# Final norm and output tail: joint rsqrt for both token tiles, output tiles allocated together, stores split over two DMA queues

A Trainium2 kernel in Tile, reviewed for correctness before it was run.

## The reference

~~~python
import math
import jax
import jax.numpy as jnp
from jax import lax
import numpy as np
D_MODEL = 1024
BATCH = 1
SEQ = 512
DEPTH = 2
N_MIXERS = 2
N_POOL_LAYERS = (DEPTH + 1) // 2
N_ATTN_LAYERS = DEPTH // 2
POOL_WINDOWS = (2, 4, 8, 16)
N_POOL_GROUPS = len(POOL_WINDOWS)
POOL_GC = D_MODEL // N_POOL_GROUPS
HEAD_DIM = 64
N_HEADS = D_MODEL // HEAD_DIM
N_KV_HEADS = 4
N_GROUPS = N_HEADS // N_KV_HEADS
WINDOW = 128
BLOCK = 128
QKV_DIM = (N_HEADS + 2 * N_KV_HEADS) * HEAD_DIM
D_FF = 2816
CONV_W = 3
RMS_EPS = 1e-6
kernel_name = "hybrid_pool_swa_sink_alibi_convffn"
def rms_norm(x, g):
    xf = x.astype(jnp.float32)
    y = xf * lax.rsqrt(jnp.mean(xf * xf, axis=-1, keepdims=True) + RMS_EPS)
    return (y * g.astype(jnp.float32)).astype(x.dtype)
def alibi_slopes(n_heads):
    h = jnp.arange(1, n_heads + 1, dtype=jnp.float32)
    return jnp.exp2(-8.0 / n_heads * h)
def pool_mixer(h, w, b, scale):
    B, S, D = h.shape
    hf = h.astype(jnp.float32)
    csum = jnp.cumsum(hf, axis=1)
    t1 = jnp.arange(1, S + 1)
    outs = []
    for gi, win in enumerate(POOL_WINDOWS):
        sl = slice(gi * POOL_GC, (gi + 1) * POOL_GC)
        c = csum[..., sl]
        lo = jnp.pad(c, ((0, 0), (win, 0), (0, 0)))[:, :S]
        count = jnp.minimum(t1, win).astype(jnp.float32)
        mean = (c - lo) / count[None, :, None]
        outs.append(mean - hf[..., sl])
    p = jnp.stack(outs, axis=2).astype(h.dtype)
    y = jnp.einsum('bsgc,gcd->bsgd', p, w) + b
    return y.reshape(B, S, D) * scale
def swa_sink_attention(h, w_qkv, b_qkv, sinks, w_o):
    B, S, _ = h.shape
    nb = S // BLOCK
    qkv = h @ w_qkv + b_qkv
    q = qkv[..., :N_HEADS * HEAD_DIM].reshape(B, nb, BLOCK, N_KV_HEADS, N_GROUPS, HEAD_DIM)
    k = qkv[..., N_HEADS * HEAD_DIM:(N_HEADS + N_KV_HEADS) * HEAD_DIM].reshape(B, S, N_KV_HEADS, HEAD_DIM)
    v = qkv[..., (N_HEADS + N_KV_HEADS) * HEAD_DIM:].reshape(B, S, N_KV_HEADS, HEAD_DIM)
    def band(t):
        tp = jnp.pad(t, ((0, 0), (BLOCK, 0), (0, 0), (0, 0)))[:, :S]
        prev = tp.reshape(B, nb, BLOCK, N_KV_HEADS, HEAD_DIM)
        cur = t.reshape(B, nb, BLOCK, N_KV_HEADS, HEAD_DIM)
        return jnp.concatenate([prev, cur], axis=2)
    kb, vb = band(k), band(v)
    scores = jnp.einsum('bnqkgd,bnskd->bnkgqs', q, kb).astype(jnp.float32) * (HEAD_DIM ** -0.5)
    qi = jnp.arange(BLOCK)[:, None]
    kj = jnp.arange(2 * BLOCK)[None, :]
    dist = qi + BLOCK - kj
    key_pos = jnp.arange(nb)[:, None] * BLOCK - BLOCK + jnp.arange(2 * BLOCK)[None, :]
    mask = ((dist >= 0) & (dist < WINDOW))[None] & (key_pos >= 0)[:, None, :]
    slopes = alibi_slopes(N_HEADS).reshape(N_KV_HEADS, N_GROUPS)
    bias = -slopes[:, :, None, None] * dist.astype(jnp.float32)[None, None]
    scores = jnp.where(mask[None, :, None, None], scores + bias, -jnp.inf)
    sink = sinks.astype(jnp.float32).reshape(N_KV_HEADS, N_GROUPS)[None, None, :, :, None, None]
    m = jnp.maximum(jnp.max(scores, axis=-1, keepdims=True), sink)
    p = jnp.exp(scores - m)
    denom = jnp.sum(p, axis=-1, keepdims=True) + jnp.exp(sink - m)
    probs = (p / denom).astype(v.dtype)
    o = jnp.einsum('bnkgqs,bnskd->bnqkgd', probs, vb).reshape(B, S, N_HEADS * HEAD_DIM)
    return o @ w_o
def conv_glu_ffn(h, w_in, conv_w, conv_b, w_out):
    u = h @ w_in
    c = lax.conv_general_dilated(
        u, conv_w[:, None, :].astype(u.dtype), window_strides=(1,),
        padding=[(CONV_W - 1, 0)], dimension_numbers=('NWC', 'WIO', 'NWC'),
        feature_group_count=2 * D_FF) + conv_b
    a, g = c[..., :D_FF], c[..., D_FF:]
    return (a * jax.nn.silu(g)) @ w_out
def setup_inputs(seed: int = 0) -> dict:
    key = jax.random.key(seed)
    ks = jax.random.split(key, 16)
    f32 = jnp.float32
    nrm = lambda k, shape, s: jax.random.normal(k, shape, f32) * s
    return {
        "x": nrm(ks[0], (BATCH, SEQ, D_MODEL), 1.0),
        "pool_w": nrm(ks[1], (N_POOL_LAYERS, N_POOL_GROUPS, POOL_GC, POOL_GC), POOL_GC ** -0.5),
        "pool_b": nrm(ks[2], (N_POOL_LAYERS, N_POOL_GROUPS, POOL_GC), 0.02),
        "pool_scale": 1.0 + nrm(ks[3], (N_POOL_LAYERS, D_MODEL), 0.05),
        "attn_w_qkv": nrm(ks[4], (N_ATTN_LAYERS, D_MODEL, QKV_DIM), D_MODEL ** -0.5),
        "attn_b_qkv": nrm(ks[5], (N_ATTN_LAYERS, QKV_DIM), 0.02),
        "attn_sinks": nrm(ks[6], (N_ATTN_LAYERS, N_HEADS), 0.5),
        "attn_w_o": nrm(ks[7], (N_ATTN_LAYERS, N_HEADS * HEAD_DIM, D_MODEL), (N_HEADS * HEAD_DIM) ** -0.5),
        "norm_mix": 1.0 + nrm(ks[8], (DEPTH, D_MODEL), 0.05),
        "norm_ffn": 1.0 + nrm(ks[9], (DEPTH, D_MODEL), 0.05),
        "ffn_w_in": nrm(ks[10], (DEPTH, D_MODEL, 2 * D_FF), D_MODEL ** -0.5),
        "ffn_conv_w": nrm(ks[11], (DEPTH, CONV_W, 2 * D_FF), CONV_W ** -0.5),
        "ffn_conv_b": nrm(ks[12], (DEPTH, 2 * D_FF), 0.02),
        "ffn_w_out": nrm(ks[13], (DEPTH, D_FF, D_MODEL), D_FF ** -0.5),
        "norm_f": 1.0 + nrm(ks[14], (D_MODEL,), 0.05),
    }
def reference(x, pool_w, pool_b, pool_scale, attn_w_qkv, attn_b_qkv, attn_sinks, attn_w_o,
              norm_mix, norm_ffn, ffn_w_in, ffn_conv_w, ffn_conv_b, ffn_w_out, norm_f):
    h = x
    for i in range(DEPTH):
        hn = rms_norm(h, norm_mix[i])
        j = i // N_MIXERS
        if i % N_MIXERS == 0:
            mix = pool_mixer(hn, pool_w[j], pool_b[j], pool_scale[j])
        else:
            mix = swa_sink_attention(hn, attn_w_qkv[j], attn_b_qkv[j], attn_sinks[j], attn_w_o[j])
        h = h + mix
        hn = rms_norm(h, norm_ffn[i])
        h = h + conv_glu_ffn(hn, ffn_w_in[i], ffn_conv_w[i], ffn_conv_b[i], ffn_w_out[i])
    return rms_norm(h, norm_f)
_drawn_inputs = setup_inputs
def setup_inputs(seed=0):
    import zlib
    import numpy as np
    out = dict(_drawn_inputs(seed))
    spreads = {}
    factors = {'pool_b': 2.841, 'attn_b_qkv': 4.116, 'attn_sinks': 3.635, 'ffn_conv_b': 3.384}
    for name, (base, spread) in spreads.items():
        noise = np.random.default_rng([zlib.crc32(name.encode()), seed]).standard_normal(out[name].shape)
        drawn = base * np.exp(spread * noise) if base else spread * noise
        out[name] = jnp.asarray(drawn.astype(out[name].dtype))
    for name, factor in factors.items():
        out[name] = (out[name] * factor).astype(out[name].dtype)
    return out
~~~

## The kernel before

This version passed the check below.

~~~python
from contextlib import ExitStack
import concourse.bass as bass
import concourse.tile as tile
from concourse import mybir
from concourse._compat import with_exitstack
from concourse.masks import make_identity
F32 = mybir.dt.float32
F32R = mybir.dt.float32r
I32 = mybir.dt.int32
AF = mybir.ActivationFunctionType
ALU = mybir.AluOpType
AX = mybir.AxisListType
P = 128
D = 1024
S = 512
NC = D // P
NT = S // P
WINDOWS = (2, 4, 8, 16)
BW = P + 16
FF = 2816
NF = FF // P
NFH = NF // 2
HD = 64
NH = 16
NKV = 4
EPS = 1e-6
MASKED = -1.0e32
V_PB = 0
V_PS = V_PB + NC
V_NM = V_PS + NC
V_NFF = V_NM + 2 * NC
V_NFIN = V_NFF + 2 * NC
V_BQKV = V_NFIN + NC
V_CW = V_BQKV + 12
V_CB = V_CW + 2 * 3 * 2 * NF
V_BV = V_CB + 2 * 2 * NF
V_SINK = V_BV + 256
NV = V_SINK + NH
@with_exitstack
def trunk(ctx: ExitStack, tc: tile.TileContext, x_tok, x_t, vecs, w_pool, w_kq, w_v, w_o, w_in, w_out, out_a, out_b):
    nc = tc.nc
    V, A, G, T = nc.vector, nc.scalar, nc.gpsimd, nc.tensor
    PSUM = bass.MemoryType.PSUM
    cst = ctx.enter_context(tc.tile_pool(name="cst", bufs=1))
    wp = ctx.enter_context(tc.tile_pool(name="wp", bufs=4))
    xp = ctx.enter_context(tc.tile_pool(name="xp", bufs=NC))
    sm = ctx.enter_context(tc.tile_pool(name="sm", bufs=2))
    def small(pool, n, words, dt=F32, **kw):
        return pool.tile([P, words], dt, **kw)[:, :n]
    pp = ctx.enter_context(tc.tile_pool(name="pp", bufs=1, space=PSUM))
    banks = [pp.tile([P, S], F32, name=f"bank{i}") for i in range(8)]
    rings = {}
    def bank(tag):
        rings[tag].append(rings[tag].pop(0))
        return banks[rings[tag][-1]]
    def mm3(ps, w, x, start, stop, **kw):
        (wh, wl), (xh, xl) = w, x
        T.matmul(ps, lhsT=wh, rhs=xh, start=start, stop=False, **kw)
        T.matmul(ps, lhsT=wh, rhs=xl, start=False, stop=False, **kw)
        T.matmul(ps, lhsT=wl, rhs=xh, start=False, stop=stop, **kw)
    def fetch(src, n, name):
        raw = wp.tile([P, 1024], F32, tag="raw", name=f"{name}_raw", bufs=3)
        nc.sync.dma_start(raw[:, :n], src)
        return raw
    def weights(src, n, name, eng=None, raw=None):
        raw = raw or fetch(src, n, name)
        h = wp.tile([P, 1024], F32R, tag="wh", name=f"{name}_h")
        l = wp.tile([P, 1024], F32R, tag="wl", name=f"{name}_l")
        A.activation(h[:, :n], raw[:, :n], AF.Copy)
        (eng or V).tensor_tensor(l[:, :n], raw[:, :n], h[:, :n].bitcast(F32), ALU.subtract)
        return h, l
    def part(w, k, m=P):
        return tuple(t[:, k * m : (k + 1) * m] for t in w)
    def in_weights(layer, j, s, eng=None, raw=None):
        return weights(w_in[layer, j, s], D, f"wi{layer}_{j}_{s}", eng, raw)
    def out_weights(layer, half, m):
        w = [
            weights(w_out[layer, half, m, :, a * P : b * P], (b - a) * P, f"wo{layer}_{half}_{m}_{a}")
            for a, b in ((0, 6), (6, NFH))
        ]
        return [part(w[k // 6], k % 6) for k in range(NFH)]
    def kept_weights(layer, half, m):
        res = []
        for a in range(0, NFH, 4):
            n = (min(a + 4, NFH) - a) * P
            raw = fetch(w_out[layer, half, m, :, a * P : a * P + n], n, f"wk{m}_{a}")
            h = xp.tile([P, S], F32R, tag="xh", name=f"wk{m}_{a}_h")
            l = xp.tile([P, S], F32R, tag="xl", name=f"wk{m}_{a}_l")
            A.activation(h[:, :n], raw[:, :n], AF.Copy)
            V.tensor_tensor(l[:, :n], raw[:, :n], h[:, :n].bitcast(F32), ALU.subtract)
            res += [part((h, l), k) for k in range(n // P)]
        return res
    eps = small(cst, 1, 32, name="eps")
    V.memset(eps, EPS)
    def load_root(x, name):
        A.activation(small(sm, 1, 32, tag="root", name=name), x, AF.Sqrt)
    load_root(eps, "root0")
    first = tc.tile_pool(name="first", bufs=1)
    fst = first.__enter__()
    xt = fst.tile([P, NT, D], F32, name="xt")
    for i in range(NT):
        nc.sync.dma_start(xt[:, i, :], x_tok[i * P : (i + 1) * P, :])
    vec = small(cst, NV, -(-NV // 64) * 64, name="vec")
    wpool_raw = [fst.tile([P, 1024], F32, name=f"wpool{g}_raw") for g in range(2)]
    for g in range(2):
        nc.sync.dma_start(wpool_raw[g], w_pool[:, g * 1024 : (g + 1) * 1024])
    nc.sync.dma_start(vec, vecs)
    h = [xp.tile([P, S], F32, tag="h", name=f"h{c}") for c in range(NC)]
    def col(i):
        return vec[:, i : i + 1]
    ident = cst.tile([P, P], F32, name="ident")
    make_identity(nc, ident)
    rc = small(fst, 16, 64, name="rc")
    for t in range(15):
        G.memset(rc[:, t : t + 1], 1.0 / (t + 1))
    band = fst.tile([P, 8, BW], F32, name="band")
    for edge in (True, False):
        for g, w in enumerate(WINDOWS):
            b = band[:, 4 * edge + g, :]
            G.memset(b, 1.0 / w)
            G.affine_select(b, b, [[1, BW]], ALU.is_ge, 0.0, base=0, channel_multiplier=-1)
            G.affine_select(b, b, [[-1, BW]], ALU.is_ge, 0.0, base=w - 1, channel_multiplier=1)
            G.affine_select(b, b, [[1, BW]], ALU.not_equal, 1.0 / w - 1.0, base=0, channel_multiplier=-1)
            if edge:
                f = b[:, : w - 1]
                G.affine_select(f, rc[:, : w - 1], [[1, w - 1]], ALU.is_ge, 0.0, base=0, channel_multiplier=-1)
                G.tensor_tensor(f, f, ident[:, : w - 1], ALU.subtract)
    ones = cst.tile([P, P], F32, name="ones")
    G.memset(ones, 1.0)
    def rsqrt_mean(dst, ssq, n, root=False):
        def tmp(k, dt=F32):
            return small(sm, n, 16, dt, tag=f"rs_{k}", name=f"rs_{k}", bufs=4)
        v = tmp("v")
        y = tmp("y")
        if root:
            A.activation(y, ssq, AF.Sqrt, bias=eps, scale=1.0 / D)
            V.tensor_scalar(v, ssq, -0.5 / D, -0.5 * EPS, ALU.mult, ALU.add)
            V.reciprocal(y, y)
        else:
            V.tensor_scalar(v, ssq, 1.0 / D, EPS, ALU.mult, ALU.add)
            sh = tmp("i", I32)
            V.tensor_scalar(sh, v.bitcast(I32), 1, None, ALU.logical_shift_right)
            V.tensor_scalar(y.bitcast(I32), sh, -1.0, float(0x5F3759DF), ALU.mult, ALU.add)
            V.tensor_scalar(v, v, -0.5, None, ALU.mult)
        t = tmp("t")
        steps = 1 if root else 3
        for it in range(steps):
            z = dst if it == steps - 1 else y
            if n == 1:
                V.scalar_tensor_tensor(t, y, y, v, ALU.mult, ALU.mult)
            else:
                V.tensor_tensor(t, y, y, ALU.mult)
                V.tensor_tensor(t, t, v, ALU.mult)
            V.scalar_tensor_tensor(z, t, 1.5, y, ALU.add, ALU.mult)
    class Norm:
        def __init__(self, name):
            self.name = name
            self.acc = None
        def square(self, c, lo, hi):
            sq = sm.tile([P, S], F32, tag="sq", name=f"{self.name}_sq{c}_{lo}")
            A.activation(sq[:, lo:hi], h[c][:, lo:hi], AF.Square)
            return sq
        def add(self, c, lo=0, hi=S, eng=G):
            if self.acc is None:
                self.acc = sm.tile([P, S], F32, tag="sqa", name=f"{self.name}_acc", bufs=1)
                A.activation(self.acc[:, lo:hi], h[c][:, lo:hi], AF.Square)
                return
            sq = self.square(c, lo, hi)
            eng.tensor_tensor(self.acc[:, lo:hi], self.acc[:, lo:hi], sq[:, lo:hi], ALU.add)
        def stats(self, ps, tiles=range(NT)):
            n = len(tiles)
            for i, j in enumerate(tiles):
                T.matmul(ps[:, 2 * i : 2 * i + 2], lhsT=self.acc[:, j * P : (j + 1) * P], rhs=ones[:, :2], start=True, stop=True)
            r = small(sm, NT, 32, tag="r", name=f"{self.name}_r")
            rsqrt_mean(r[:, :n], ps[:, : 2 * n].rearrange("p (a b) -> p a b", b=2)[:, :, 0], n)
            return r
        def spread(self, ps, r, tiles=range(NT)):
            dg = sm.tile([P, S], F32, tag="sq", name=f"{self.name}_d")
            for i, j in enumerate(tiles):
                sl = slice(j * P, (j + 1) * P)
                V.tensor_scalar(dg[:, sl], ident, r[:, i : i + 1], None, ALU.mult)
                T.matmul(ps[:, sl], lhsT=ones, rhs=dg[:, sl], start=True, stop=True)
            rb = sm.tile([P, S], F32, tag="rb", name=f"{self.name}_rb", bufs=1)
            lo, hi = tiles[0] * P, (tiles[-1] + 1) * P
            A.activation(rb[:, lo:hi], ps[:, lo:hi], AF.Copy)
            return rb
    def split_scaled(src, g, name):
        xh = xp.tile([P, S], F32R, tag="xh", name=f"{name}_h")
        xl = xp.tile([P, S], F32R, tag="xl", name=f"{name}_l")
        A.activation(xh, src, AF.Copy, scale=g)
        V.scalar_tensor_tensor(xl, src, g, xh.bitcast(F32), ALU.mult, ALU.subtract)
        return xh, xl
    def pool_mixer(norm, xs, ws):
        r0 = small(fst, NT, 32, name="r0")
        ss0 = small(fst, NT, 32, name="ss0")
        warm = small(fst, BW, 192, name="warm")
        V.memset(warm, 0.0)
        for i in range(12):
            T.matmul(banks[-1][:, :BW], lhsT=warm[:, :P], rhs=warm, start=True, stop=True)
        for i in range(NT):
            junk = fst.tile([P, D], F32, tag="junk", name=f"junk{i}")
            A.activation(junk, xt[:, i, :], AF.Square, accum_out=ss0[:, i : i + 1])
            rsqrt_mean(r0[:, i : i + 1], ss0[:, i : i + 1], 1, root=True)
            V.tensor_scalar(xt[:, i, :], xt[:, i, :], r0[:, i : i + 1], None, ALU.mult)
            n = min(BW, S - i * P)
            for c in range(NC):
                T.matmul(
                    banks[c][:, i * P : i * P + n],
                    lhsT=xt[:, i, c * P : (c + 1) * P],
                    rhs=band[:, (0 if i else 4) + c // 2, :n],
                    start=(i == 0),
                    stop=(i == NT - 1),
                    skip_group_check=True,
                )
        wpool = []
        for g in range(4):
            raw = wpool_raw[g // 2][:, (g % 2) * 512 : (g % 2 + 1) * 512]
            hh = fst.tile([P, 512], F32R, name=f"wpool{g}_h")
            ll = fst.tile([P, 512], F32R, name=f"wpool{g}_l")
            A.activation(hh, raw, AF.Copy)
            G.tensor_tensor(ll, raw, hh.bitcast(F32), ALU.subtract)
            wpool.append((hh, ll))
        pre = [(0, 1), (0, 0), (1, 1), (1, 0)]
        raws = [fetch(w_in[0, j, t], D, f"wi0_{j}_{t}") for j, t in pre[:3]] + [None]
        for c in range(NC):
            nc.sync.dma_start(h[c], x_t[:, c, :])
        pool_x = []
        for c in range(NC):
            pool_x.append(split_scaled(banks[c], col(V_NM + c), f"px{c}"))
            if c % 2:
                ws.append(in_weights(0, *pre[c // 2], G, raws[c // 2]))
        bs = small(cst, NC, 64, name="bs")
        V.tensor_tensor(bs, vec[:, V_PB : V_PB + NC], vec[:, V_PS : V_PS + NC], ALU.mult)
        for c in range(NC):
            A.activation(h[c], h[c], AF.Identity, bias=bs[:, c : c + 1])
            g = c // 2
            ps = bank("ps")
            for k in range(2):
                w = tuple(t[:, k * 256 + (c % 2) * P :][:, :P] for t in wpool[g])
                mm3(ps, w, pool_x[2 * g + k], k == 0, k == 1)
            V.scalar_tensor_tensor(h[c], ps, col(V_PS + c), h[c], ALU.mult, ALU.add)
            xs.append(split_scaled(h[c], col(V_NFF + c), f"f0x{c}"))
            norm.add(c)
    def conv_chunk(fp, layer, ps, rb, m, name):
        u = fp.tile([P, S], F32, tag="u", name=f"{name}_u", bufs=3)
        V.tensor_tensor(u, ps, rb, ALU.mult)
        cw = [col(V_CW + (layer * 3 + t) * 2 * NF + m) for t in range(3)]
        t = fp.tile([P, S], F32, tag="t", name=f"{name}_t", bufs=4)
        A.activation(t, u, AF.Identity, bias=col(V_CB + layer * 2 * NF + m), scale=cw[2])
        V.scalar_tensor_tensor(t[:, 1:], u[:, : S - 1], cw[1], t[:, 1:], ALU.mult, ALU.add)
        V.scalar_tensor_tensor(t[:, 2:], u[:, : S - 2], cw[0], t[:, 2:], ALU.mult, ALU.add)
        return t
    def mlp_in(fp, layer, half, xs, norm, rb, ws0=None):
        todo = [(j, s) for j in range(half * NFH, (half + 1) * NFH) for s in (1, 0)]
        groups = [[t] for t in todo] if rb is not None else [todo[:4]] + [[t] for t in todo[4:]]
        z, conv, pend, r = [], {}, [], None
        for group in groups:
            ws = ws0 or [in_weights(layer, j, s) for j, s in group]
            ws0 = None
            pss = [bank("ps") for j, s in group]
            for k in range(NC):
                for w, ps in zip(ws, pss):
                    mm3(ps, part(w, k), xs[k], k == 0, k == NC - 1)
            pend += zip(group, pss)
            if rb is None:
                if r is None:
                    r = norm.stats(bank("aux"))
                    continue
                rb = norm.spread(bank("aux"), r)
            for (j, s), ps in pend:
                conv[s] = conv_chunk(fp, layer, ps, rb, s * NF + j, f"c{layer}_{j}_{s}")
                if s == 1:
                    A.activation(conv[1], conv[1], AF.Silu)
                    continue
                zz = fp.tile([P, S], F32, tag="zz", name=f"zz{layer}_{j}")
                V.tensor_tensor(zz, conv[0], conv[1], ALU.mult)
                zh = fp.tile([P, S], F32R, tag="zh", name=f"zh{layer}_{j}", bufs=NFH + 2)
                zl = fp.tile([P, S], F32R, tag="zl", name=f"zl{layer}_{j}", bufs=NFH + 2)
                A.activation(zh, zz, AF.Copy)
                V.tensor_tensor(zl, zz, zh.bitcast(F32), ALU.subtract)
                z.append((zh, zl))
            pend = []
        return z, rb
    def mlp_out(layer, half, z, after):
        for m in range(NC):
            w = out_weights(layer, half, m)
            ps = bank("ps")
            for k in range(NFH):
                mm3(ps, w[k], z[k], k == 0, k == NFH - 1)
            V.tensor_tensor(h[m], ps, h[m], ALU.add)
            if after is not None:
                after(m)
    norm0, norm1, norm2, norm3 = (Norm(f"n{i}") for i in range(4))
    xs0, xs1, xs2 = [], [], []
    def after0(m):
        xs1.append(split_scaled(h[m], col(V_NM + NC + m), f"ax{m}"))
        norm1.add(m)
    rings.update(ps=[0, 1, 2, 3, 4, 5], aux=[6, 7])
    ws0 = []
    pool_mixer(norm0, xs0, ws0)
    first.__exit__(None, None, None)
    with tc.tile_pool(name="fp0", bufs=2) as fp:
        z, rb = mlp_in(fp, 0, 0, xs0, norm0, None, ws0)
        mlp_out(0, 0, z, None)
        z, rb = mlp_in(fp, 0, 1, xs0, None, rb)
        mlp_out(0, 1, z, after0)
    rings.update(t=[6, 7], s=[2, 3, 4], pj=[5, 0], av=[1])
    with tc.tile_pool(name="ap", bufs=2) as ap:
        dist = ap.tile([P, 2 * P], F32, name="dist", bufs=1)
        G.iota(dist, [[1, 2 * P]], base=-P, channel_multiplier=-1, allow_small_or_imprecise_dtypes=True)
        G.affine_select(dist, dist, [[-1, 2 * P]], ALU.is_ge, MASKED, base=P, channel_multiplier=1)
        G.affine_select(dist, dist, [[1, 2 * P]], ALU.is_gt, MASKED, base=0, channel_multiplier=-1)
        slopes = [2.0 ** (-8.0 / NH * (i + 1)) for i in range(NH)]
        qs = small(ap, NC, 32, name="qs", bufs=1)
        for i in range(NH):
            G.memset(qs[(i % 2) * HD : (i % 2 + 1) * HD, i // 2 : i // 2 + 1], HD**-0.5 / slopes[i])
        bqs = small(ap, NC, 32, name="bqs", bufs=1)
        V.tensor_tensor(bqs, vec[:, V_BQKV : V_BQKV + 8], qs, ALU.mult)
        vh = ap.tile([P, NT, 9 * HD], F32R, name="vh", bufs=1)
        vl = ap.tile([P, NT, 9 * HD], F32R, name="vl", bufs=1)
        for t in (vh, vl):
            G.memset(t.bitcast(F32), 0.0)
        nsink = small(ap, NH, 64, name="nsink", bufs=1)
        V.tensor_scalar(nsink, vec[:, V_SINK : V_SINK + NH], -1.0, None, ALU.mult)
        def proj(i, ps, ks=range(NC), w=None):
            w = w or weights(w_kq[i], D, f"kq{i}", G if i > 3 else V)
            for k in ks:
                mm3(ps, part(w, k), xs1[k], k == 0, k == NC - 1)
            return w
        kps = [bank("t") for c in range(2)]
        kw = [weights(w_kq[i], D, f"kq{i}") for i in range(2)]
        w0 = weights(w_kq[2], D, "kq2")
        wv = [weights(w_v[:, :1024], 1024, "wv0")]
        for k in range(NC):
            for c in range(2):
                proj(c, kps[c], [k], kw[c])
        r = norm1.stats(bank("av"))
        qps = bank("pj")
        proj(2, qps, w=w0)
        rb = norm1.spread(bank("s"), r)
        wv.append(weights(w_v[:, 1024:], 1024, "wv1"))
        vps = [bank("s") for a in range(2)]
        for j in range(NT):
            for k in range(NC):
                xk = tuple(t[:, j * P : (j + 1) * P] for t in xs1[k])
                wk = part(wv[k // 4], k % 4, 256)
                mm3(vps[j // 2][:, (j % 2) * 256 : (j % 2 + 1) * 256], xk, wk, k == 0, k == NC - 1)
        ku = []
        for c in range(2):
            u = ap.tile([P, S], F32, name=f"ku{c}", bufs=1)
            V.tensor_tensor(u, kps[c], rb, ALU.mult)
            V.tensor_scalar(u, u, col(V_BQKV + 8 + c), None, ALU.add)
            ku.append(u)
        def keys(n):
            src = slice((n % 2) * HD, (n % 2 + 1) * HD)
            dst = slice((1 - n % 2) * HD, (2 - n % 2) * HD)
            u = ku[n // 2]
            kh = ap.tile([P, S], F32R, tag="kh", name=f"kh{n}")
            kl = ap.tile([P, S], F32R, tag="kl", name=f"kl{n}")
            A.activation(kh[src], u[src], AF.Copy)
            V.tensor_tensor(kl[src], u[src], kh[src].bitcast(F32), ALU.subtract)
            A.activation(kh[dst], u[src], AF.Copy)
            V.tensor_copy(kl[dst], kl[src].bitcast(F32))
            return kh, kl
        def queries(c, ps):
            u = sm.tile([P, S], F32, tag="sq", name=f"q{c}_u")
            V.tensor_tensor(u, ps, rb, ALU.mult)
            A.activation(u, u, AF.Identity, scale=qs[:, c : c + 1], bias=bqs[:, c : c + 1])
            res = []
            for par in range(2):
                src = slice(par * HD, (par + 1) * HD)
                dst = slice((1 - par) * HD, (2 - par) * HD)
                t = ap.tile([P, S], F32R, tag="q", name=f"q{c}_{par}", bufs=8)
                A.activation(t[src], u[src], AF.Copy)
                V.tensor_tensor(t[dst], u[src], t[src].bitcast(F32), ALU.subtract)
                res.append(t)
            return res
        key = {0: keys(0)}
        q = {0: queries(0, qps)}
        qps = bank("pj")
        proj(3, qps)
        for j in range(NT):
            ps = vps[j // 2][:, (j % 2) * 256 : (j % 2 + 1) * 256]
            vv = ap.tile([P, 256], F32, tag="vv", name=f"vv{j}", bufs=1)
            V.scalar_tensor_tensor(vv, ps, r[:, j : j + 1], vec[:, V_BV : V_BV + 256], ALU.mult, ALU.add)
            dh, dl = (t[:, j, : 8 * HD].rearrange("p (n z d) -> p n z d", n=4, z=2)[:, :, 1, :] for t in (vh, vl))
            v4 = vv.rearrange("p (n d) -> p n d", n=4)
            A.activation(dh, v4, AF.Copy)
            V.tensor_tensor(dl, v4, dh.bitcast(F32), ALU.subtract)
        q[1] = queries(1, qps)
        oh = ap.tile([P, NC, S], F32R, name="oh", bufs=1)
        ol = ap.tile([P, NC, S], F32R, name="ol", bufs=1)
        wo_w, wo_ps = {}, {}
        def fill_q(c):
            st = {}
            for k in range(NC):
                if k == 0:
                    st["ps"] = bank("pj")
                    st["w"] = None
                st["w"] = proj(2 + c, st["ps"], [k], st["w"])
                if k == NC - 1:
                    q[c] = queries(c, st["ps"])
                yield
        def wo_steps(m, ks):
            for k in ks:
                mm3(wo_ps[m], part(wo_w[m], k), (oh[:, k, :], ol[:, k, :]), k == 0, k == NC - 1)
                yield
        def fill_wo(m, tag, ks):
            if m not in wo_w:
                wo_w[m] = weights(w_o[m], D, f"wo{m}", G if m < 4 else V)
                wo_ps[m] = bank(tag)
            yield from wo_steps(m, ks)
        def work():
            for c in range(2, NC):
                for _ in fill_q(c):
                    yield 0
            for m, ks in ((0, range(4)), (1, range(4)), (0, range(4, 6)), (1, range(4, 6))):
                yield 2 * ks.stop
                for _ in fill_wo(m, "pj", ks):
                    yield 2 * ks.stop
            for m in range(2, 4):
                yield NU
                for _ in fill_wo(m, "s", range(6)):
                    yield NU
        units = [(n, b) for n in range(NKV) for b in range(NT)]
        NU = len(units)
        todo = work()
        need, done = [0], [0]
        def fill(upto, have):
            while done[0] < upto and need[0] <= have:
                need[0] = next(todo, 100)
                done[0] += 1
        def scores(n, b):
            w = P if b == 0 else 2 * P
            neg = small(ap, 4, 32, tag="neg", name=f"neg{n}{b}", bufs=3)
            den = small(ap, 4, 16, tag="den", name=f"den{n}{b}", bufs=3)
            es = small(ap, 4, 16, tag="es", name=f"es{n}{b}", bufs=3)
            sink = nsink[:, 4 * n : 4 * n + 4]
            kk = max(b - 1, 0) * P
            sc = []
            for pr in range(2):
                ps = bank("s")
                st = ap.tile([P, 2, 2 * P], F32, tag="sc", name=f"sc{n}{b}{pr}", bufs=6)
                for par in range(2):
                    o = ps[:, par * 256 : par * 256 + 256]
                    qt = q[2 * n + pr][par][:, b * P : (b + 1) * P]
                    for x, kt in enumerate(key[n]):
                        T.matmul(o, lhsT=qt, rhs=kt[:, kk : kk + 256], start=x == 0, stop=x == 1)
                for par in range(2):
                    i = 2 * pr + par
                    V.tensor_tensor_reduce(
                        out=st[:, par, :w],
                        in0=ps[:, par * 256 : par * 256 + w],
                        in1=dist[:, 2 * P - w :],
                        scale=-slopes[4 * n + i],
                        scalar=sink[:, i : i + 1],
                        op0=ALU.add,
                        op1=ALU.min,
                        accum_out=neg[:, i : i + 1],
                    )
                sc.append(st)
            G.tensor_tensor(es, neg, sink, ALU.subtract)
            heads = [sc[i // 2][:, i % 2, :w] for i in range(4)]
            for i, t in enumerate(heads):
                A.activation(t, t, AF.Exp, bias=neg[:, i : i + 1], scale=-1.0, accum_out=den[:, i : i + 1])
            A.activation(es, es, AF.Exp)
            V.tensor_tensor(den, den, es, ALU.add)
            V.reciprocal(den, den)
            for i, t in enumerate(heads):
                G.tensor_scalar(t, t, den[:, i : i + 1], 1.0, ALU.mult, ALU.mult)
            return sc
        def transposed(n, b, sc):
            pt = []
            for kb in range(1 if b == 0 else 2):
                ps = bank("t")
                for i in range(4):
                    T.transpose(ps[:, i * P : (i + 1) * P], sc[i // 2][:, i % 2, kb * P : (kb + 1) * P], ident)
                th = ap.tile([P, S], F32R, tag="th", name=f"th{n}{b}{kb}")
                tl = ap.tile([P, S], F32R, tag="tl", name=f"tl{n}{b}{kb}")
                A.activation(th, ps, AF.Copy)
                V.tensor_tensor(tl, ps, th.bitcast(F32), ALU.subtract)
                pt.append((th, tl))
            return pt
        def weighted(n, b, pt):
            ps = bank("av")[:, : 2 * P]
            steps = [(kb, par) for kb in range(len(pt)) for par in range(2)]
            for i, (kb, par) in enumerate(steps):
                j = b - len(pt) + 1 + kb
                c0 = (2 * n + 1) * HD - par * HD
                vw = tuple(t[:, j, c0 : c0 + P] for t in (vh, vl))
                px = tuple(t.rearrange("p (a z q) -> p a z q", a=2, z=2)[:, :, par, :] for t in pt[kb])
                mm3(ps, vw, px, i == 0, i == len(steps) - 1)
            p2 = ps.rearrange("p (a q) -> p a q", a=2)
            dh, dl = (t[:, 2 * n : 2 * n + 2, b * P : (b + 1) * P] for t in (oh, ol))
            A.activation(dh, p2, AF.Copy)
            V.tensor_tensor(dl, p2, dh.bitcast(F32), ALU.subtract)
        RATE = 4
        sc, pt = {}, {}
        for i in range(NU + 3):
            base = i * RATE
            have = max(i - 3, 0) if i < NU else NU
            if i < NU:
                n, b = units[i]
                if b == 0:
                    fill(2 * n * NC, 0)
                sc[i] = scores(n, b)
                if b == 2 and n + 1 < NKV:
                    key[n + 1] = keys(n + 1)
            fill(base + 2 * RATE / 3, have)
            if 0 <= i - 3 < NU:
                weighted(*units[i - 3], pt.pop(i - 3))
                have += 1
            if 0 <= i - 2 < NU:
                pt[i - 2] = transposed(*units[i - 2], sc.pop(i - 2))
            fill(base + RATE, have)
        fill(1000, NU)
        for m in range(NC):
            for _ in fill_wo(m, "t", range(6, NC) if m in wo_w else range(NC)):
                pass
            V.tensor_tensor(h[m], wo_ps[m], h[m], ALU.add)
            xs2.append(split_scaled(h[m], col(V_NFF + NC + m), f"f1x{m}"))
            norm2.add(m)
    HS = S // 2
    with tc.tile_pool(name="fp1", bufs=2) as fp:
        rings.update(ps=[5, 0, 1, 2, 3, 4], aux=[6, 7])
        z, rb = mlp_in(fp, 1, 0, xs2, norm2, None)
        mlp_out(1, 0, z, None)
        z, rb = mlp_in(fp, 1, 1, xs2, None, rb)
        rings.update(y=[6, 7], aux=[4, 5])
        tok = [[banks[2 * j + a] for a in range(2)] for j in range(2)]
        hg = [fp.tile([P, S], F32, tag="hg", name=f"hg{m}", bufs=NC) for m in range(NC)]
        def chunk(m, w, lo, hi):
            ps = bank("y")[:, lo:hi]
            for k in range(NFH):
                mm3(ps, w[k], tuple(t[:, lo:hi] for t in z[k]), k == 0, k == NFH - 1)
            V.tensor_tensor(h[m][:, lo:hi], ps, h[m][:, lo:hi], ALU.add)
            if hi == HS or m < NC - 1:
                scale_chunk(m, lo, hi)
        def scale_chunk(m, lo, hi):
            A.activation(hg[m][:, lo:hi], h[m][:, lo:hi], AF.Copy, scale=col(V_NFIN + m))
        def turn(m):
            for j in range(2):
                o = tok[j][m // 4][:, (m % 4) * P : (m % 4 + 1) * P]
                T.transpose(o, hg[m][:, HS + j * P : HS + (j + 1) * P], ident)
        NB = NC - 3
        for m in range(NB):
            chunk(m, out_weights(1, 1, m), 0, S)
            norm3.add(m)
            if m:
                turn(m - 1)
            else:
                load_root(norm3.acc[:, :1], "root1")
        w = {m: (kept_weights if m == NB else out_weights)(1, 1, m) for m in range(NB, NC)}
        for m in range(NB, NC):
            chunk(m, w[m], 0, HS)
            norm3.add(m, 0, HS)
            if m == NB:
                turn(NB - 1)
        for m in range(NB, NC):
            chunk(m, w[m], HS, S)
            if m == NB:
                ra = norm3.stats(bank("aux"), range(2))
            elif m == NB + 1:
                rb = norm3.spread(bank("aux"), ra, range(2))
                turn(NB)
                for c in range(NC):
                    o = fp.tile([P, HS], F32, tag="o", name=f"o{c}", bufs=4)
                    G.tensor_tensor(o, hg[c][:, :HS], rb[:, :HS], ALU.mult)
                    nc.sync.dma_start(out_a[c], o)
            if m < NC - 1:
                norm3.add(m, HS, S, V)
        turn(NC - 2)
        sq = norm3.square(NC - 1, HS, S)
        scale_chunk(NC - 1, HS, S)
        ps = bank("aux")
        for x, t in enumerate((norm3.acc, sq)):
            for j in range(2):
                T.matmul(
                    ps[:, 2 * j : 2 * j + 2],
                    lhsT=t[:, HS + j * P : HS + (j + 1) * P],
                    rhs=ones[:, :2],
                    start=x == 0 and j == 0,
                    stop=x == 1,
                    skip_group_check=True,
                )
        turn(NC - 1)
        r = small(sm, NT, 32, tag="r", name="n3b_r")
        for j in range(2):
            rsqrt_mean(r[:, j : j + 1], ps[:, 2 * j : 2 * j + 1], 1, root=True)
        for j in range(2):
            for a in range(2):
                o = fp.tile([P, S], F32, tag="ob", name=f"ob{j}{a}", bufs=4)
                if a:
                    A.activation(o, tok[j][a], AF.Copy, scale=r[:, j : j + 1])
                else:
                    V.tensor_scalar(o, tok[j][a], r[:, j : j + 1], None, ALU.mult)
                nc.sync.dma_start(out_b[j * P : (j + 1) * P, a * S : (a + 1) * S], o)
def kernel(**inputs):
    import numpy as np
    import concourse.bacc as bacc
    from concourse.bass_utils import run_bass_kernel_spmd
    a = {k: np.asarray(v) for k, v in inputs.items()}
    def cols(v):
        v = v.reshape(-1, v.shape[-1] // P, P)
        return v.transpose(2, 0, 1).reshape(P, -1)
    b_qkv = a["attn_b_qkv"][0]
    vecs = np.concatenate(
        [
            cols(a["pool_b"].reshape(1, D)),
            cols(a["pool_scale"]),
            cols(a["norm_mix"]),
            cols(a["norm_ffn"]),
            cols(a["norm_f"].reshape(1, D)),
            cols(b_qkv.reshape(1, -1)),
            cols(a["ffn_conv_w"].reshape(6, 2 * FF)),
            cols(a["ffn_conv_b"]),
            np.broadcast_to(b_qkv[None, -256:], (P, 256)),
            np.broadcast_to(a["attn_sinks"], (P, NH)),
        ],
        axis=1,
    )
    def tiles(w, k, m):
        n = w.shape[1] // m
        return w.reshape(k, P, n, m).transpose(2, 1, 0, 3).reshape(n, P, k * m)
    x = a["x"][0]
    w_qkv = a["attn_w_qkv"][0]
    kq = tiles(w_qkv[:, :1280], NC, P)
    w_in = np.stack([tiles(w, NC, P).reshape(2, NF, P, D).transpose(1, 0, 2, 3) for w in a["ffn_w_in"]])
    w_out = np.stack([np.stack([tiles(w[i * FF // 2 : (i + 1) * FF // 2], NFH, P) for i in range(2)]) for w in a["ffn_w_out"]])
    arrays = {
        "x_tok": x,
        "x_t": x.reshape(S, NC, P).transpose(2, 1, 0),
        "vecs": vecs,
        "w_pool": a["pool_w"][0].reshape(4, 2, P, 256).transpose(2, 0, 1, 3).reshape(P, 2048),
        "w_kq": np.concatenate([kq[8:], kq[:8]]),
        "w_v": tiles(w_qkv[:, 1280:], NC, 256)[0],
        "w_o": tiles(a["attn_w_o"][0], NC, P),
        "w_in": w_in,
        "w_out": w_out,
    }
    arrays = {k: np.ascontiguousarray(v) for k, v in arrays.items()}
    nc = bacc.Bacc("TRN2", target_bir_lowering=False, num_devices=1)
    args = [nc.dram_tensor(k, v.shape, mybir.dt.from_np(v.dtype), kind="ExternalInput").ap() for k, v in arrays.items()]
    out_a = nc.dram_tensor("out_a", (NC, P, S // 2), F32, kind="ExternalOutput").ap()
    out_b = nc.dram_tensor("out_b", (S // 2, D), F32, kind="ExternalOutput").ap()
    with tile.TileContext(nc) as tc:
        trunk(tc, *args, out_a, out_b)
    r = run_bass_kernel_spmd(nc, [arrays], core_ids=[0])
    a, b = (np.asarray(r.results[0][k]) for k in ("out_a", "out_b"))
    return np.concatenate([a.reshape(D, S // 2).T, b], axis=0).reshape(1, S, D)
~~~

## The change

The end of the kernel normalises the last 256 tokens and stores them. The change computes the inverse root mean square of both token tiles in one two-column call instead of two one-column calls, which shortens the chain of small Vector and Scalar instructions. The four scaled output tiles are then produced on Vector and Scalar, and all stores follow. The last store is issued from the Scalar queue so that its issue time does not wait behind the three on Sync.

~~~diff
--- before.py
+++ after.py
@@ -584,18 +584,16 @@
                     skip_group_check=True,
                 )
         turn(NC - 1)
         r = small(sm, NT, 32, tag="r", name="n3b_r")
+        rsqrt_mean(r[:, :2], ps[:, :4].rearrange("p (a b) -> p a b", b=2)[:, :, 0], 2, root=True)
+        o = {(j, a): fp.tile([P, S], F32, tag="ob", name=f"ob{j}{a}", bufs=4) for j in range(2) for a in range(2)}
         for j in range(2):
-            rsqrt_mean(r[:, j : j + 1], ps[:, 2 * j : 2 * j + 1], 1, root=True)
-        for j in range(2):
-            for a in range(2):
-                o = fp.tile([P, S], F32, tag="ob", name=f"ob{j}{a}", bufs=4)
-                if a:
-                    A.activation(o, tok[j][a], AF.Copy, scale=r[:, j : j + 1])
-                else:
-                    V.tensor_scalar(o, tok[j][a], r[:, j : j + 1], None, ALU.mult)
-                nc.sync.dma_start(out_b[j * P : (j + 1) * P, a * S : (a + 1) * S], o)
+            V.tensor_scalar(o[j, 0], tok[j][0], r[:, j : j + 1], None, ALU.mult)
+            A.activation(o[j, 1], tok[j][1], AF.Copy, scale=r[:, j : j + 1])
+        for j, a in ((0, 0), (0, 1), (1, 0), (1, 1)):
+            q = nc.scalar if (j, a) == (1, 1) else nc.sync
+            q.dma_start(out_b[j * P : (j + 1) * P, a * S : (a + 1) * S], o[j, a])
 def kernel(**inputs):
     import numpy as np
     import concourse.bacc as bacc
     from concourse.bass_utils import run_bass_kernel_spmd
~~~

## The check

The check is the build for the chip, then a run in the instruction-level simulator with its race detector on. The run must end, and the outputs must be finite and agree with the reference within bounds. The ways it can end:

A. it passes
B. a data race: two accesses to the same memory (SBUF, PSUM or DRAM) that nothing orders, a PSUM bank conflict among them
C. a semaphore race: a wait that different increments can meet, or an increment or clear that is not ordered with a wait and can change what the wait sees
D. deadlock or hang: instructions wait on each other for ever, whether the build finds the cycle, the simulator stops, or the run times out
E. NaN or inf turns up in an output or on the way
F. wrong values: finite, but they differ from the reference by more than the check allows
G. a read of memory that was never written or still holds another tile's data, or an access out of bounds
H. the build refuses the kernel: no space, an operand or instruction that the hardware rules do not allow, or a check of the builder such as low-precision accumulation
I. the chip stops the program with an error

## The review, before the run

Only the tail after `turn(NC - 1)` changes, so the review covers the statistics, the four output tiles, the four stores and the rebound names.

**Statistics input.** `ps = bank("aux")` is the third draw from `aux=[4, 5]`, so it is bank 4. Its first user, `ra`, has already been consumed by `spread`.
- Four matmuls write columns 0–3. Only the first has `start=True`. The j=1, x=0 matmul finds cleared bits and overwrites; the x=1 pair accumulates.
- The view `ps[:, :4].rearrange("p (a b) -> p a b", b=2)[:, :, 0]` selects columns 0 and 2, the same columns the old code read one at a time.
- `Norm.stats` already builds this exact expression for `range(2)`, so shape and rearrange are known to build.
- The new combination is this stride-2 PSUM view feeding `A.activation(y, ssq, AF.Sqrt, ...)`. The offsets are 4-byte aligned, and ScalarE already reads a multi-dimensional PSUM view in `weighted`.

**rsqrt_mean with n=2 and root=True.** This pairing is new.
- `y = 1/sqrt(ssq/D + eps)` and `v = -0.5*(ssq/D + eps)`.
- The `n != 1` branch gives `t = y*y*v`, then `z = (t + 1.5)*y`, which is one correct Newton step.
- With `steps = 1`, z is `dst = r[:, :2]`, so both columns are written before they are used as scalars.
- The temporaries are `[P, 16]` tiles sliced to 2, with unchanged tags and sizes. No unwritten column is read.

**PSUM conflicts.** ScalarE and VectorE both read bank 4 in `rsqrt_mean`, as they did before. Tile orders same-bank accesses within a tensor. The scaling reads use `banks[2 * j + a]`: VectorE takes banks 0 and 2, ScalarE takes 1 and 3. The transposes into those banks are earlier writes to the same tiles and are tracked. The `y` ring is banks 6 and 7, so it is separate.

**Output tiles.** The comprehension makes four tiles with tag `ob` and `bufs=4`, with explicit names. Four live tiles fit four slots, so nothing waits for a release and the earlier allocation cannot deadlock. Slot size is unchanged, so SBUF use is unchanged. Each tile is fully written, `[P, S]`, before its store.

**Stores.** The rows `j * P : (j + 1) * P` and columns `a * S : (a + 1) * S` tile `out_b` (256 × 1024) exactly once. Completion order across queues therefore does not matter. All are plain fp32 copies, which the Scalar queue may issue as HWDGE (the Trainium skill, "DMA: Bandwidth & Descriptors").

**The place that deserves the least trust** is `q = nc.scalar if (j, a) == (1, 1) else nc.sync`, the only DMA issued from ScalarE in the kernel.
- Its source `o[1, 1]` is written by ScalarE itself. Program order alone would not guarantee that the data has landed.
- Tile sees the read-after-write on the tile and treats engine and sequencer as separate processors, so it emits a wait.
- If the DMA shares a completion lane with a Sync DMA, a count could in principle be ambiguous. Tile generates all these semaphores, issuing from SP and ACT is a supported mix, and only the final drain waits on these stores.

**Python names.** `q` was the dict of queries captured by `fill_q` and `scores`. `fill(1000, NU)` has exhausted the generator and every `scores` call has been traced long before the rebinding. `o` becomes a dict, but `turn` and `scores` have their own local `o`. `fp` is visible inside the comprehension.

**Numerics.** For each token the formula and rounding order match the one-column path: `(y*y)*v`, then add 1.5, then multiply by `y`. `AF.Copy` with a per-partition `scale` was already used here.

Chances: A 94%, B 1%, C 1.5%, D 0.5%, E 0.5%, F 0.5%, G 0.5%, H 1%, I 0.5%.

Forecast: A

## The result

The version passed the check. It also gave the right result on a Trainium2 chip.

## An earlier try

An earlier version of this change gave wrong values:

~~~text
output 0 (1, 512, 1024): relative error 3.622e-01 (under 2e-2 is asked for); farthest at (0, 399, 714): -0.1045018807053566 for -4.314820766448975
~~~

From that version to this one:

~~~diff
--- before.py
+++ after.py
@@ -23,8 +23,6 @@
 HD = 64
 NH = 16
 NKV = 4
-NB = NC - 3
-LW = (NC - NB) * P
 EPS = 1e-6
 MASKED = -1.0e32
 V_PB = 0
@@ -39,7 +37,7 @@
 V_SINK = V_BV + 256
 NV = V_SINK + NH
 @with_exitstack
-def trunk(ctx: ExitStack, tc: tile.TileContext, x_tok, x_t, vecs, w_pool, w_kq, w_v, w_o, w_in, w_out, w_last, g_last, out_a, out_b):
+def trunk(ctx: ExitStack, tc: tile.TileContext, x_tok, x_t, vecs, w_pool, w_kq, w_v, w_o, w_in, w_out, out_a, out_b):
     nc = tc.nc
     V, A, G, T = nc.vector, nc.scalar, nc.gpsimd, nc.tensor
     PSUM = bass.MemoryType.PSUM
@@ -81,21 +79,16 @@
             for a, b in ((0, 6), (6, NFH))
         ]
         return [part(w[k // 6], k % 6) for k in range(NFH)]
-    def last_weights():
+    def kept_weights(layer, half, m):
         res = []
-        for a in range(0, NFH, 2):
-            n = min(2, NFH - a)
-            raw = fetch(w_last[:, a * LW : (a + n) * LW], n * LW, f"wk{a}")
-            if a < NC:
-                pairs = [[xp.tile([P, S], F32R, tag=t, name=f"wk{a + i}_{t}")[:, :LW] for t in ("xh", "xl")] for i in range(n)]
-            else:
-                both = [wp.tile([P, 1024], F32R, tag=t, name=f"wk{a}_{t}") for t in ("wh", "wl")]
-                pairs = [[t[:, i * LW : (i + 1) * LW] for t in both] for i in range(n)]
-            for i, (h, l) in enumerate(pairs):
-                x = raw[:, i * LW : (i + 1) * LW]
-                A.activation(h, x, AF.Copy)
-                V.tensor_tensor(l, x, h.bitcast(F32), ALU.subtract)
-            res += [tuple(p) for p in pairs]
+        for a in range(0, NFH, 4):
+            n = (min(a + 4, NFH) - a) * P
+            raw = fetch(w_out[layer, half, m, :, a * P : a * P + n], n, f"wk{m}_{a}")
+            h = xp.tile([P, S], F32R, tag="xh", name=f"wk{m}_{a}_h")
+            l = xp.tile([P, S], F32R, tag="xl", name=f"wk{m}_{a}_l")
+            A.activation(h[:, :n], raw[:, :n], AF.Copy)
+            V.tensor_tensor(l[:, :n], raw[:, :n], h[:, :n].bitcast(F32), ALU.subtract)
+            res += [part((h, l), k) for k in range(n // P)]
         return res
     eps = small(cst, 1, 32, name="eps")
     V.memset(eps, EPS)
@@ -536,70 +529,70 @@
         rings.update(y=[6, 7], aux=[4, 5])
         tok = [[banks[2 * j + a] for a in range(2)] for j in range(2)]
         hg = [fp.tile([P, S], F32, tag="hg", name=f"hg{m}", bufs=NC) for m in range(NC)]
-        gl = fp.tile([P, S], F32, tag="u", name="gl", bufs=3)[:, :LW]
-        nc.sync.dma_start(gl, g_last)
-        def chunk(m, w, hi):
-            ps = bank("y")[:, :hi]
+        def chunk(m, w, lo, hi):
+            ps = bank("y")[:, lo:hi]
             for k in range(NFH):
-                mm3(ps, w[k], tuple(t[:, :hi] for t in z[k]), k == 0, k == NFH - 1)
-            V.tensor_tensor(h[m][:, :hi], ps, h[m][:, :hi], ALU.add)
-            A.activation(hg[m][:, :hi], h[m][:, :hi], AF.Copy, scale=col(V_NFIN + m))
-            norm3.add(m, 0, hi)
+                mm3(ps, w[k], tuple(t[:, lo:hi] for t in z[k]), k == 0, k == NFH - 1)
+            V.tensor_tensor(h[m][:, lo:hi], ps, h[m][:, lo:hi], ALU.add)
+            if hi == HS or m < NC - 1:
+                scale_chunk(m, lo, hi)
+        def scale_chunk(m, lo, hi):
+            A.activation(hg[m][:, lo:hi], h[m][:, lo:hi], AF.Copy, scale=col(V_NFIN + m))
         def turn(m):
             for j in range(2):
                 o = tok[j][m // 4][:, (m % 4) * P : (m % 4 + 1) * P]
                 T.transpose(o, hg[m][:, HS + j * P : HS + (j + 1) * P], ident)
+        NB = NC - 3
         for m in range(NB):
-            chunk(m, out_weights(1, 1, m), S)
+            chunk(m, out_weights(1, 1, m), 0, S)
+            norm3.add(m)
             if m:
                 turn(m - 1)
             else:
                 load_root(norm3.acc[:, :1], "root1")
-        w = last_weights()
+        w = {m: (kept_weights if m == NB else out_weights)(1, 1, m) for m in range(NB, NC)}
         for m in range(NB, NC):
-            chunk(m, [part(x, m - NB) for x in w], HS)
+            chunk(m, w[m], 0, HS)
+            norm3.add(m, 0, HS)
             if m == NB:
                 turn(NB - 1)
-                ps = bank("aux")
-                for j in range(2):
-                    t = norm3.acc[:, HS + j * P : HS + (j + 1) * P]
-                    T.matmul(ps[:, 2 * j : 2 * j + 2], lhsT=t, rhs=ones[:, :2], start=True, stop=True)
-                ba, bv = (small(sm, 2, 32, tag="nb", name=f"n3b_{x}") for x in "av")
-                p2 = ps[:, :4].rearrange("p (a b) -> p a b", b=2)[:, :, 0]
-                V.tensor_scalar(ba, p2, 1.0 / D, EPS, ALU.mult, ALU.add)
-                V.tensor_scalar(bv, ba, -0.5, None, ALU.mult)
-        last = [tok[j][1][:, S - LW :] for j in range(2)]
+        for m in range(NB, NC):
+            chunk(m, w[m], HS, S)
+            if m == NB:
+                ra = norm3.stats(bank("aux"), range(2))
+            elif m == NB + 1:
+                rb = norm3.spread(bank("aux"), ra, range(2))
+                turn(NB)
+                for c in range(NC):
+                    o = fp.tile([P, HS], F32, tag="o", name=f"o{c}", bufs=4)
+                    G.tensor_tensor(o, hg[c][:, :HS], rb[:, :HS], ALU.mult)
+                    nc.sync.dma_start(out_a[c], o)
+            if m < NC - 1:
+                norm3.add(m, HS, S, V)
+        turn(NC - 2)
+        sq = norm3.square(NC - 1, HS, S)
+        scale_chunk(NC - 1, HS, S)
+        ps = bank("aux")
+        for x, t in enumerate((norm3.acc, sq)):
+            for j in range(2):
+                T.matmul(
+                    ps[:, 2 * j : 2 * j + 2],
+                    lhsT=t[:, HS + j * P : HS + (j + 1) * P],
+                    rhs=ones[:, :2],
+                    start=x == 0 and j == 0,
+                    stop=x == 1,
+                    skip_group_check=True,
+                )
+        turn(NC - 1)
+        r = small(sm, NT, 32, tag="r", name="n3b_r")
+        rsqrt_mean(r[:, :2], ps[:, :4].rearrange("p (a b) -> p a b", b=2)[:, :, 0], 2, root=True)
+        o = {(j, a): fp.tile([P, S], F32, tag="ob", name=f"ob{j}{a}", bufs=4) for j in range(2) for a in range(2)}
         for j in range(2):
-            sl = slice(HS + j * P, HS + (j + 1) * P)
-            for i in range(NC - NB):
-                T.matmul(
-                    last[j][:, i * P : (i + 1) * P], lhsT=h[NB + i][:, sl], rhs=ident, start=True, stop=False, skip_group_check=True
-                )
-            for k in range(NFH):
-                zk = tuple(t[:, sl] for t in z[k])
-                mm3(last[j], zk, w[k], False, k == NFH - 1, skip_group_check=True)
-                if j == 0 and k == 3:
-                    ra = norm3.stats(bank("aux"), range(2))
-                elif j == 1 and k == 0:
-                    rb = norm3.spread(bank("aux"), ra, range(2))
-                    for c in range(NC):
-                        o = fp.tile([P, HS], F32, tag="o", name=f"o{c}", bufs=4)
-                        G.tensor_tensor(o, hg[c][:, :HS], rb[:, :HS], ALU.mult)
-                        nc.sync.dma_start(out_a[c], o)
-            ss, y, v, t, rj = (small(sm, 1, 16, tag=f"rs_{x}", name=f"n3b{j}_{x}", bufs=4) for x in ("v", "y", "t", "i", "r"))
-            junk = sm.tile([P, S], F32, tag="sq", name=f"n3b{j}_sq")
-            A.activation(junk[:, :LW], last[j], AF.Square, accum_out=ss)
-            A.activation(y, ss, AF.Sqrt, bias=ba[:, j : j + 1], scale=1.0 / D)
-            V.tensor_scalar(v, ss, -0.5 / D, bv[:, j : j + 1], ALU.mult, ALU.add)
-            V.reciprocal(y, y)
-            V.scalar_tensor_tensor(t, y, y, v, ALU.mult, ALU.mult)
-            V.scalar_tensor_tensor(rj, t, 1.5, y, ALU.add, ALU.mult)
-            o = [fp.tile([P, S], F32, tag="ob", name=f"ob{j}{a}", bufs=4) for a in range(2)]
-            A.activation(o[0], tok[j][0], AF.Copy, scale=rj)
-            V.scalar_tensor_tensor(o[1][:, S - LW :], last[j], rj, gl, ALU.mult, ALU.mult)
-            V.tensor_scalar(o[1][:, : S - LW], tok[j][1][:, : S - LW], rj, None, ALU.mult)
-            for a, q in enumerate((nc.sync, nc.scalar)):
-                q.dma_start(out_b[j * P : (j + 1) * P, a * S : (a + 1) * S], o[a])
+            V.tensor_scalar(o[j, 0], tok[j][0], r[:, j : j + 1], None, ALU.mult)
+            A.activation(o[j, 1], tok[j][1], AF.Copy, scale=r[:, j : j + 1])
+        for j, a in ((0, 0), (0, 1), (1, 0), (1, 1)):
+            q = nc.scalar if (j, a) == (1, 1) else nc.sync
+            q.dma_start(out_b[j * P : (j + 1) * P, a * S : (a + 1) * S], o[j, a])
 def kernel(**inputs):
     import numpy as np
     import concourse.bacc as bacc
@@ -642,8 +635,6 @@
         "w_o": tiles(a["attn_w_o"][0], NC, P),
         "w_in": w_in,
         "w_out": w_out,
-        "w_last": a["ffn_w_out"][1][FF // 2 :, NB * P :].reshape(NFH, P, LW).transpose(1, 0, 2).reshape(P, NFH * LW),
-        "g_last": np.broadcast_to(a["norm_f"].reshape(1, D)[:, NB * P :], (P, LW)),
     }
     arrays = {k: np.ascontiguousarray(v) for k, v in arrays.items()}
     nc = bacc.Bacc("TRN2", target_bir_lowering=False, num_devices=1)
~~~

## Why

The version passed the check and gave the right result on a chip. Four places carry the outcome; the first is unchanged from the kernel before.

**Statistics in one bank.** Four matmuls write columns 0–3 of bank 4 with `start=x == 0 and j == 0`. The first clears the bank's written-bits. The j=1 matmul of x=0 finds its bits clear and overwrites, and the x=1 pair adds. With `start=x == 0` alone, the j=1 start would clear the bits of j=0's columns. The x=1 matmul for j=0 would then replace its partial sum, losing seven of the eight channel blocks (not run).

**The earlier try shows what that kind of slip costs.** It seeded the residual with three identity matmuls into one bank, each with `start=True`. It then accumulated over the whole span with `mm3(last[j], zk, w[k], False, k == NFH - 1, skip_group_check=True)`.

By the Trainium skill's PSUM page, a start clears the bits of the whole 2 KiB bank on the quadrants written. Only the third seed therefore kept its bits. The first accumulating matmul overwrote the seeds of i=0 and i=1, channels 640–895, and the residual was lost there.

The farthest element fits. Token 399 is j=1, row 15, and channel 714 is 640 + 74, so i=0. The kernel gave -0.1045018807053566 for -4.314820766448975. A quarter of the channels on half of the tokens is one eighth of the output. If the error there is about as large as the values, that part alone gives a relative error near sqrt(1/8) = 0.354. The sum of squares was taken from the same `last[j]`, so the scale of the other channels of those tokens was off too. The tool reports 3.622e-01.

The present version drops the seeding. It adds the residual on Vector with `V.tensor_tensor(h[m][:, lo:hi], ps, h[m][:, lo:hi], ALU.add)`.

**The two-column view.** `ps[:, :4].rearrange("p (a b) -> p a b", b=2)[:, :, 0]` takes columns 0 and 2. Each token tile fills two equal columns because the right operand is `ones[:, :2]`. A plain `ps[:, :2]` would give the first tile's sum twice and scale the rows of j=1 by the wrong factor (not run). In `rsqrt_mean`, n=2 takes the two `tensor_tensor` lines. They compute the same `(y*y)*v` as the one-column line, and the last step writes both columns of `r[:, :2]`.

**Output tiles.** Four tiles of tag `ob` meet `bufs=4`, so all four can be live before any store. With three slots, the first write of `o[1, 1]` would have to wait for an earlier tile's store (not run).

**The store on the Scalar queue.** `q = nc.scalar if (j, a) == (1, 1) else nc.sync` sends a tile that ScalarE itself has just written. Tile tracks the write and the read of that tile and emits the wait. The four destinations cover `out_b` without overlap, so the order between queues does not matter. The earlier try stored from both queues too, and what it is reported to have got wrong is values.

**What is not settled.** The earlier try differs in many lines at once, and no run removes only the repeated starts. Its cause rests on the bank rule, one coordinate and one error size. No timing is shown, so any gain in speed is unknown.

## On a chip

ScalarE and VectorE both read bank 4 in `rsqrt_mean`, and on silicon two engines on one bank and quadrant at the same time raise an error even when both only read (the Trainium skill, "PSUM — Partial Sum Buffer"). Tile orders accesses to one bank within a tensor, the check counts an unordered bank conflict as a data race, and the version passed it. The result shown says this version was also right on a Trainium2 chip, which agrees with that for what was run there.

## The review in hindsight

The forecast of A was right. Three steps decided it: the column count ("selects columns 0 and 2, the same columns the old code read one at a time"), the slot count ("Four live tiles fit four slots"), and the coverage of `out_b` by the four stores.

The reading of the start flags, "Only the first has `start=True`", also matters most in view of the earlier try, whose wrong values fit a breach of that rule.

The review gave its least trust to the store issued from ScalarE. That was a reasonable place, being the only new kind of instruction in the change, and it held. Its argument there rests on what Tile does rather than on a line of the kernel; the run bears it out. No real flaw shows.

## What to carry to other kernels

When several accumulation groups share a PSUM bank, list every matmul with a start flag in issue order and mark which columns still have their bits set when the next adding matmul arrives; one start clears the written-bits of the whole bank on the quadrants it writes. Within one bank and the same quadrants, a start per column block loses the partial sum of any earlier block that is added to afterwards. When scalar calls are merged into one wider call, check which columns the new view picks and which branch the new width takes. When stores are moved behind all producers, count the live tiles against `bufs`.
